# Rescheduling of the RG-LRU block pipeline on ScalarE and VectorE, with a second gelu buffer and a separate buffer for the gated input

A Trainium2 kernel in raw Bass, reviewed for correctness before it was run.

## The reference

~~~python
import math
import jax, jax.numpy as jnp
from jax import lax
import numpy as np
D_MODEL = 2048
BATCH = 1
SEQ = 256
DEPTH = 2
CHUNK = 64
N_MIXERS = 2
HEAD_DIM = 64
N_HEADS = D_MODEL // HEAD_DIM
N_KV_HEADS = N_HEADS // 8
GROUP = N_HEADS // N_KV_HEADS
WINDOW = 128
WINDOW_CHUNKS = WINDOW // CHUNK
QKV_DIM = (N_HEADS + 2 * N_KV_HEADS) * HEAD_DIM
ROPE_THETA = 10000.0
LRU_WIDTH = D_MODEL
GATE_BLOCKS = 8
GATE_BLOCK_W = LRU_WIDTH // GATE_BLOCKS
CONV_WIDTH = 4
LRU_C = 8.0
D_FF = 4 * D_MODEL
NORM_EPS = 1e-6
NEG_INF = -1e30
kernel_name = "hybrid_swa_sink_rglru_sqrelu_trunk"
def rms_norm(x, g):
    xf = x.astype(jnp.float32)
    y = xf * lax.rsqrt(jnp.mean(xf * xf, axis=-1, keepdims=True) + NORM_EPS)
    return (y * g.astype(jnp.float32)).astype(x.dtype)
def rope(x, pos):
    half = x.shape[-1] // 2
    freqs = ROPE_THETA ** (-jnp.arange(half, dtype=jnp.float32) / half)
    ang = pos[:, None] * freqs[None, :]
    cos = jnp.cos(ang)[None, :, None, :]
    sin = jnp.sin(ang)[None, :, None, :]
    xf = x.astype(jnp.float32)
    x1, x2 = xf[..., :half], xf[..., half:]
    out = jnp.concatenate([x1 * cos - x2 * sin, x2 * cos + x1 * sin], axis=-1)
    return out.astype(x.dtype)
def swa_sink_attention(h, w_qkv, b_qkv, sinks, w_o, b_o):
    B, S, _ = h.shape
    nc = S // CHUNK
    qkv = h @ w_qkv + b_qkv
    q = qkv[..., : N_HEADS * HEAD_DIM].reshape(B, S, N_HEADS, HEAD_DIM)
    k = qkv[..., N_HEADS * HEAD_DIM: (N_HEADS + N_KV_HEADS) * HEAD_DIM].reshape(B, S, N_KV_HEADS, HEAD_DIM)
    v = qkv[..., (N_HEADS + N_KV_HEADS) * HEAD_DIM:].reshape(B, S, N_KV_HEADS, HEAD_DIM)
    pos = jnp.arange(S, dtype=jnp.float32)
    q = rope(q, pos)
    k = rope(k, pos)
    qb = q.reshape(B, nc, CHUNK, N_KV_HEADS, GROUP, HEAD_DIM)
    pad = ((0, 0), (WINDOW_CHUNKS - 1, 0), (0, 0), (0, 0), (0, 0))
    kp = jnp.pad(k.reshape(B, nc, CHUNK, N_KV_HEADS, HEAD_DIM), pad)
    vp = jnp.pad(v.reshape(B, nc, CHUNK, N_KV_HEADS, HEAD_DIM), pad)
    k_band = jnp.concatenate([kp[:, j:j + nc] for j in range(WINDOW_CHUNKS)], axis=2)
    v_band = jnp.concatenate([vp[:, j:j + nc] for j in range(WINDOW_CHUNKS)], axis=2)
    key_chunk = (jnp.arange(nc)[:, None] - (WINDOW_CHUNKS - 1)
                 + (jnp.arange(WINDOW_CHUNKS * CHUNK) // CHUNK)[None, :])
    valid = (key_chunk >= 0)[None, :, None, None, None, :]
    scale = 1.0 / math.sqrt(HEAD_DIM)
    scores = jnp.einsum('bcqkgd,bcskd->bckgqs', qb.astype(jnp.float32),
                        k_band.astype(jnp.float32)) * scale
    scores = jnp.where(valid, scores, NEG_INF)
    sink = sinks.astype(jnp.float32).reshape(N_KV_HEADS, GROUP)[None, None, :, :, None, None]
    sink = jnp.broadcast_to(sink, scores.shape[:-1] + (1,))
    probs = jax.nn.softmax(jnp.concatenate([scores, sink], axis=-1), axis=-1)[..., :-1]
    out = jnp.einsum('bckgqs,bcskd->bcqkgd', probs.astype(v.dtype), v_band)
    out = out.reshape(B, S, N_HEADS * HEAD_DIM)
    return out @ w_o + b_o
def rglru_block(h, w_in, b_in, conv_w, conv_b, gate_a_w, gate_a_b, gate_x_w, gate_x_b, lam, w_out, b_out):
    B, S, _ = h.shape
    proj = h @ w_in + b_in
    y_br = jax.nn.gelu(proj[..., :LRU_WIDTH], approximate=True)
    x_br = proj[..., LRU_WIDTH:]
    xp = jnp.pad(x_br, ((0, 0), (CONV_WIDTH - 1, 0), (0, 0)))
    xc = conv_b
    for tap in range(CONV_WIDTH):
        xc = xc + xp[:, tap:tap + S] * conv_w[tap]
    xh = xc.reshape(B, S, GATE_BLOCKS, GATE_BLOCK_W)
    r = jax.nn.sigmoid((jnp.einsum('bsnd,nde->bsne', xh, gate_a_w).reshape(B, S, LRU_WIDTH)
                        + gate_a_b).astype(jnp.float32))
    i = jax.nn.sigmoid((jnp.einsum('bsnd,nde->bsne', xh, gate_x_w).reshape(B, S, LRU_WIDTH)
                        + gate_x_b).astype(jnp.float32))
    log_a = -LRU_C * r * jax.nn.softplus(-lam.astype(jnp.float32))
    a = jnp.exp(log_a)
    mult = jnp.sqrt(-jnp.expm1(2.0 * log_a))
    u = mult * (i * xc.astype(jnp.float32))
    def step(carry, inp):
        a_t, u_t = inp
        carry = a_t * carry + u_t
        return carry, carry
    h0 = jnp.zeros((B, LRU_WIDTH), jnp.float32)
    _, hs = lax.scan(step, h0, (jnp.swapaxes(a, 0, 1), jnp.swapaxes(u, 0, 1)))
    hs = jnp.swapaxes(hs, 0, 1).astype(h.dtype)
    return (hs * y_br) @ w_out + b_out
def sqrelu_mlp(h, w_up, w_down):
    return jnp.square(jax.nn.relu(h @ w_up)) @ w_down
def setup_inputs(seed: int = 0) -> dict:
    key = jax.random.key(seed)
    ks = iter(jax.random.split(key, 32))
    n_a = (DEPTH + N_MIXERS - 1) // N_MIXERS
    n_b = DEPTH // N_MIXERS
    f32 = jnp.float32
    def nrm(shape, fan_in):
        return jax.random.normal(next(ks), shape, f32) * (fan_in ** -0.5)
    def small(shape, s=0.01):
        return jax.random.normal(next(ks), shape, f32) * s
    x = jax.random.normal(next(ks), (BATCH, SEQ, D_MODEL), f32)
    mix_norm = 1.0 + small((DEPTH, D_MODEL), 0.05)
    mlp_norm = 1.0 + small((DEPTH, D_MODEL), 0.05)
    final_norm = 1.0 + small((D_MODEL,), 0.05)
    a_w_qkv = nrm((n_a, D_MODEL, QKV_DIM), D_MODEL)
    a_b_qkv = small((n_a, QKV_DIM))
    a_sinks = jax.random.normal(next(ks), (n_a, N_HEADS), f32) * 0.5
    a_w_o = nrm((n_a, N_HEADS * HEAD_DIM, D_MODEL), N_HEADS * HEAD_DIM)
    a_b_o = small((n_a, D_MODEL))
    b_w_in = nrm((n_b, D_MODEL, 2 * LRU_WIDTH), D_MODEL)
    b_b_in = small((n_b, 2 * LRU_WIDTH))
    b_conv_w = nrm((n_b, CONV_WIDTH, LRU_WIDTH), CONV_WIDTH)
    b_conv_b = small((n_b, LRU_WIDTH))
    b_gate_a_w = nrm((n_b, GATE_BLOCKS, GATE_BLOCK_W, GATE_BLOCK_W), GATE_BLOCK_W)
    b_gate_a_b = small((n_b, LRU_WIDTH))
    b_gate_x_w = nrm((n_b, GATE_BLOCKS, GATE_BLOCK_W, GATE_BLOCK_W), GATE_BLOCK_W)
    b_gate_x_b = small((n_b, LRU_WIDTH))
    u = jax.random.uniform(next(ks), (n_b, LRU_WIDTH), f32, 0.9, 0.999)
    base = u ** (1.0 / LRU_C)
    b_lambda = jnp.log(base) - jnp.log1p(-base)
    b_w_out = nrm((n_b, LRU_WIDTH, D_MODEL), LRU_WIDTH)
    b_b_out = small((n_b, D_MODEL))
    mlp_w_up = nrm((DEPTH, D_MODEL, D_FF), D_MODEL)
    mlp_w_down = nrm((DEPTH, D_FF, D_MODEL), D_FF)
    return {"x": x, "mix_norm": mix_norm, "mlp_norm": mlp_norm, "final_norm": final_norm,
            "a_w_qkv": a_w_qkv, "a_b_qkv": a_b_qkv, "a_sinks": a_sinks, "a_w_o": a_w_o, "a_b_o": a_b_o,
            "b_w_in": b_w_in, "b_b_in": b_b_in, "b_conv_w": b_conv_w, "b_conv_b": b_conv_b,
            "b_gate_a_w": b_gate_a_w, "b_gate_a_b": b_gate_a_b, "b_gate_x_w": b_gate_x_w,
            "b_gate_x_b": b_gate_x_b, "b_lambda": b_lambda, "b_w_out": b_w_out, "b_b_out": b_b_out,
            "mlp_w_up": mlp_w_up, "mlp_w_down": mlp_w_down}
def reference(x, mix_norm, mlp_norm, final_norm, a_w_qkv, a_b_qkv, a_sinks, a_w_o, a_b_o,
              b_w_in, b_b_in, b_conv_w, b_conv_b, b_gate_a_w, b_gate_a_b, b_gate_x_w, b_gate_x_b,
              b_lambda, b_w_out, b_b_out, mlp_w_up, mlp_w_down):
    h = x
    for layer in range(DEPTH):
        j = layer // N_MIXERS
        hn = rms_norm(h, mix_norm[layer])
        if layer % N_MIXERS == 0:
            mix = swa_sink_attention(hn, a_w_qkv[j], a_b_qkv[j], a_sinks[j], a_w_o[j], a_b_o[j])
        else:
            mix = rglru_block(hn, b_w_in[j], b_b_in[j], b_conv_w[j], b_conv_b[j],
                              b_gate_a_w[j], b_gate_a_b[j], b_gate_x_w[j], b_gate_x_b[j],
                              b_lambda[j], b_w_out[j], b_b_out[j])
        h = h + mix
        h = h + sqrelu_mlp(rms_norm(h, mlp_norm[layer]), mlp_w_up[layer], mlp_w_down[layer])
    return rms_norm(h, final_norm)
_drawn_inputs = setup_inputs
def setup_inputs(seed=0):
    import zlib
    import numpy as np
    out = dict(_drawn_inputs(seed))
    spreads = {}
    factors = {'a_b_qkv': 3.539,
     'a_sinks': 8.0,
     'a_b_o': 3.611,
     'b_b_in': 3.978,
     'b_conv_b': 3.937,
     'b_gate_a_b': 64.0,
     'b_gate_x_b': 29.208,
     'b_b_out': 8.0}
    for name, (base, spread) in spreads.items():
        noise = np.random.default_rng([zlib.crc32(name.encode()), seed]).standard_normal(out[name].shape)
        drawn = base * np.exp(spread * noise) if base else spread * noise
        out[name] = __import__('jax').numpy.asarray(drawn.astype(out[name].dtype))
    for name, factor in factors.items():
        out[name] = (out[name] * factor).astype(out[name].dtype)
    return out
~~~

## The kernel before

This version passed the check below.

Parts that the change does not touch are left out, as marked.

~~~python
from contextlib import ExitStack, contextmanager
import numpy as np
import concourse.bass as bass
from concourse import mybir
F32 = mybir.dt.float32
F32R = mybir.dt.float32r
ALU = mybir.AluOpType
ACT = mybir.ActivationFunctionType
AX_X = mybir.AxisListType.X
PART = 128
TOK = 256
D = 2048
KT = D // PART
HEADS = 32
KV_HEADS = 4
HD = 64
D_FF = 4 * D
GROUPS = D_FF // D
GATE_BLOCKS = 8
TAPS = 4
EPS = 1e-6
NEG_BIG = -1e30 * 8.0
SCALE = HD ** -0.5
CH_KT = 4
PAIR_N = 256
CHUNKS = KT // CH_KT
SLOTS = 2 * CHUNKS
Q_QKV = (HEADS + 2 * KV_HEADS) * HD // 512
Q_WO = D // 512
Q_MLP = GROUPS * 2 * (D // 512)
Q_IN = 2 * D // 512
QB_QKV = 0
QB_WO = QB_QKV + Q_QKV
QB_MLP0 = QB_WO + Q_WO
QB_IN = QB_MLP0 + Q_MLP
QB_OUT = QB_IN + Q_IN
QB_MLP1 = QB_OUT + Q_WO
QUADS = QB_MLP1 + Q_MLP
PAIRS = D // PAIR_N
MID_ATT = 0
MID_MLP0 = MID_ATT + PAIRS
MID_LRU = MID_MLP0 + GROUPS * PAIRS
MID_MLP1 = MID_LRU + PAIRS
VEC = {}
# ... lines 45 to 50 left out
VEC_N = _at
def late_done(q):
    return q * SLOTS + 7
class Count:
# ... lines 55 to 60 left out
    def value(self):
        return self.fixed if self.moving is None else self.moving + self.fixed
@contextmanager
def repeat(eng, start, stop, count=None, per_turn=0):
    if count is None:
        with eng.Fori(start, stop) as i:
            yield i
        return
    fixed, moving = count.fixed, count.moving
    with eng.Fori(start, stop) as i:
        turn = (i - start) * per_turn if start else i * per_turn
        count.moving = turn if moving is None else moving + turn
        yield i
        assert count.fixed - fixed == per_turn, (count.fixed - fixed, per_turn)
    count.moving = moving
    count.fixed = fixed + (stop - start) * per_turn
def build(nc, x_l, vec_d, const_d, w_qkv, w_o, w_in, ga_w, gx_w, w_out, w_up, w_down, out_l):
# ... lines 78 to 87 left out
    with ctx:
        def sb(name, shape, dt=F32, at=ctx):
            return at.enter_context(nc.sbuf_tensor(name, shape, dt))
        def sem(name):
            return ctx.enter_context(nc.semaphore(name))
# ... lines 93 to 103 left out
        rstd = sb("rstd", [PART, TOK])
        rms = sb("rms", [PART, TOK])
        vec = sb("vec", [PART, VEC_N])
        const = sb("const", [PART, 768])
        ones = sb("ones", [PART, PART])
        eps = sb("eps", [PART, 1])
        cos, sin = const[:, 0:TOK], const[:, TOK:2 * TOK]
        swap, ident = const[:, 512:640], const[:, 640:768]
        att = ExitStack()
        kpad = sb("kpad", [PART, 2, KV_HEADS, 2, 320], F32R, att)
        vcur = sb("vcur", [PART, 2, 4, 192], F32R, att)
        vraw = sb("vraw", [PART, KV_HEADS, 4, HD], F32, att)
        qz = sb("qz", [PART, 2, 4, 192], F32R, att)
        pt = sb("pt", [PART, 2, 2, 512], F32R, att)
        att.close()
        gate_hi = sb("gate_hi", [PART, 4, PAIR_N], F32R)
        gate_lo = sb("gate_lo", [PART, 4, PAIR_N], F32R)
        xc_split = sb("xc_split", [PART, 2, 2, TOK], F32R)
        gate_raw = sb("gate_raw", [PART, 4, PAIR_N])
        y = sb("y", [PART, 2, TOK])
        ys = sb("ys", [PART, 2, TOK])
        gelu = sb("gelu", [PART, 2, TOK])
        xb = sb("xb", [PART, 2, TOK + TAPS - 1])
        xc = sb("xc", [PART, 2, TOK])
        g_r = sb("g_r", [PART, 2, TOK])
        root_t = sb("root_t", [PART, 2, TOK])
        g_i = sb("g_i", [PART, 2, TOK])
        a_exp = sb("a_exp", [PART, 2, TOK])
        th = sb("th", [PART, 2, TOK])
        decay = sb("decay", [PART, 2, TOK])
        lru = sb("lru", [PART, 12, KT])
        hf = h[:, :, :].rearrange("p k t -> p (k t)")
        prob = hf[:, 0:1024]
        vt = hf[:, 1040:1680].rearrange("p (b t) -> p b t", b=2)
        qa = hf[:, 1680:2192].rearrange("p (b t) -> p b t", b=2)
        qb = hf[:, 2192:2704].rearrange("p (b t) -> p b t", b=2)
        kswap = hf[:, 2704:3216].rearrange("p (b t) -> p b t", b=2)
        stat = hf[:, 3216:3280]
        s_max, s_neg, s_sink, s_esink, s_sum, s_den, s_rden = (stat[:, 8 * i:8 * i + 8] for i in range(7))
        neg_sinks = hf[:, 3280:3344]
        ps = ctx.enter_context(nc.psum_tensor("ps", [PART, 4, 512], F32))
        aux = ctx.enter_context(nc.psum_tensor("aux", [PART, 4, 512], F32))
        x0, xs, x3 = aux[:, 0, :], aux[:, 1:3, :], aux[:, 3, :]
        raw_loaded = [sem(f"raw_loaded{i}") for i in range(SLOTS)]
        vec_loaded, const_loaded = sem("vec_loaded"), sem("const_loaded")
        x_loaded = [sem(f"x_loaded{i}") for i in range(4)]
        x_again = sem("x_again")
        hi_ready, lo_ready, wts_used = sem("hi_ready"), sem("lo_ready"), sem("wts_used")
        half_copied, psum_free = sem("half_copied"), sem("psum_free")
        h_ready, xn_hi, xn_ready = sem("h_ready"), sem("xn_hi"), sem("xn_ready")
        sq_ready, acc_ready = sem("sq_ready"), sem("acc_ready")
        consts_set = sem("consts_set")
        stats_done, rms_ready = sem("stats_done"), sem("rms_ready")
        dve_step, act_step = sem("dve_step"), sem("act_step")
        relu_ready, squared = sem("relu_ready"), sem("squared")
        mid_hi, mid_ready = sem("mid_hi"), sem("mid_ready")
        zeros_set = sem("zeros_set")
        rope_in, rotated, rot_read, roped = sem("rope_in"), sem("rotated"), sem("rot_read"), sem("roped")
        kswapped, k_hi, k_ready = sem("kswapped"), sem("k_hi"), sem("k_ready")
        vt_ready, v_transposed, v_read = sem("vt_ready"), sem("v_transposed"), sem("v_read")
        vcur_hi, vcur_ready = sem("vcur_hi"), sem("vcur_ready")
        q_hi, q_ready, scored = sem("q_hi"), sem("q_ready"), sem("scored")
        max_ready, exp_done, probs_ready = sem("max_ready"), sem("exp_done"), sem("probs_ready")
        transposed, pt_hi, pt_ready = sem("transposed"), sem("pt_hi"), sem("pt_ready")
        att_done, att_out_hi = sem("att_done"), sem("att_out_hi")
        gate_loaded, gate_hi_ready, gate_ready = sem("gate_loaded"), sem("gate_hi_ready"), sem("gate_ready")
        gates_done, y_scaled, gelu_ready = sem("gates_done"), sem("y_scaled"), sem("gelu_ready")
        sig_done, decay_in, root_done = sem("sig_done"), sem("decay_in"), sem("root_done")
        y_ready, y_sq, z_ready, y_tanh = sem("y_ready"), sem("y_sq"), sem("z_ready"), sem("y_tanh")
        x_scaled, xb_ready, tap_ready, gated = sem("x_scaled"), sem("xb_ready"), sem("tap_ready"), sem("gated")
        xc_ready, xc_hi, xc_lo = sem("xc_ready"), sem("xc_hi"), sem("xc_lo")
        scanned, lru_out, lru_hi = sem("scanned"), sem("lru_out"), sem("lru_hi")
        lam_abs, lam_exp = sem("lam_abs"), sem("lam_exp")
        hg_ready, final_ready, stored = sem("hg_ready"), sem("final_ready"), sem("stored")
        def col(name, i):
            return vec[:, bass.ds(VEC[name] + i, 1)]
        def bc2(ap):
            return ap.unsqueeze(1).to_broadcast([PART, 2, TOK])
        def h_pair(j):
            return h[:, bass.ds(j * 2, 2), :]
        block = ctx.enter_context(nc.Block())
        @block.sync
        def _(sp):
            def load(q, half_i, s, view, row_tile, column):
                if not (isinstance(q, int) and q == 0):
                    sp.wait_ge(lo_ready, (q - 1) * SLOTS + half_i * CHUNKS + s + 1)
                slot = half_i * CHUNKS + s
                sp.dma_start(w_raw[:, slot, :, :],
                             view[:, bass.ds(row_tile + s * CH_KT, CH_KT), bass.ds(column, PAIR_N)]
                             ).then_inc(raw_loaded[slot], 16)
            def load_quad(q, view, row_tile, column, column_b=None):
                for s in range(CHUNKS):
                    load(q, 0, s, view, row_tile, column)
                for s in range(CHUNKS):
                    load(q, 1, s, view, row_tile, column + PAIR_N if column_b is None else column_b)
            sp.dma_start(vec[:, :], vec_d).then_inc(vec_loaded, 16)
            for s in range(CHUNKS):
# ... lines 201 to 216 left out
            def load_lru(n):
                load_quad(n + QB_IN, in_v, 0, n * PAIR_N, n * PAIR_N + D)
                if not isinstance(n, int):
                    sp.wait_ge(gate_ready, n)
                sp.dma_start(gate_raw[:, 0:2, :], ga_v[:, bass.ds(n * 2, 2), :]).then_inc(gate_loaded, 16)
                sp.dma_start(gate_raw[:, 2:4, :], gx_v[:, bass.ds(n * 2, 2), :]).then_inc(gate_loaded, 16)
            load_lru(0)
            with sp.Fori(1, GATE_BLOCKS) as n:
                load_lru(n)
            with sp.Fori(0, Q_WO) as i:
# ... lines 227 to 243 left out
        def _(act):
            step = Count(act_step)
            def split_hi(q, half_i, s, used=None):
                slot = half_i * CHUNKS + s
                act.wait_ge(raw_loaded[slot], (q + 1) * 16)
                if used is not None:
                    act.wait_ge(wts_used, used)
                elif not (isinstance(q, int) and q == 0 and half_i == 0):
                    act.wait_ge(wts_used, (q * 2 + half_i - 1) * CHUNKS + s + 1)
                nc.scalar.activation(w_hi[:, s, :, :], w_raw[:, slot, :, :], ACT.Copy).then_inc(hi_ready, 1)
            def next_hi(q, half_i, s):
                split_hi(q, 1, s) if half_i == 0 else split_hi(q + 1, 0, s)
            def copy_half(q, half_i, bias=None, done=None):
                act.wait_ge(wts_used, (q * 2 + half_i + 1) * CHUNKS if done is None else done)
                if not (isinstance(q, int) and q == 0 and half_i == 0):
                    act.wait_ge(psum_free, q * 2 + half_i)
                src = ps[:, 2 * half_i:2 * half_i + 2, TOK:2 * TOK]
                if bias is None:
                    nc.scalar.activation(half[:, :, :], src, ACT.Copy).then_inc(half_copied, 1)
                    return
# ... lines 264 to 281 left out
            def residual(q, half_i, j, bias=None, norm=None, done=None):
                copy_half(q, half_i, bias, done)
                if norm is not None:
                    n, gain = norm
                    norm_operand(j, j + (8 * (n - 1) + 1), gain)
# ... lines 287 to 387 left out
            def up_step(q, half_i, j, relus, norm=None):
                for s in range(3):
                    next_hi(q, half_i, s)
                if norm is not None:
                    root(norm)
                copy_half(q, half_i)
# ... lines 394 to 420 left out
            def gate_sigmoids(n):
# ... lines 422 to 425 left out
                for b in range(2):
                    last = nc.scalar.activation(g_i[:, b, :], aux[:, 1, b * TOK:(b + 1) * TOK], ACT.Sigmoid,
                                                bias=col("gx_b", n * 2 + b))
                last.then_inc(sig_done, 1)
# ... lines 430 to 434 left out
            def decay_exp(n):
                for b in range(2):
                    last = nc.scalar.activation(a_exp[:, b, :], g_r[:, b, :], ACT.Exp,
                                                scale=lru[:, 0, bass.ds(n * 2 + b, 1)])
                last.then_inc(decay_in, 1)
            def y_bias_and_square(n):
                act.wait_ge(y_scaled, n + 1)
                if not (isinstance(n, int) and n == 0):
                    act.wait_ge(gelu_ready, n)
                for b in range(2):
                    last = nc.scalar.activation(y[:, b, :], u[:, b, :], ACT.Identity, bias=col("b_in", n * 2 + b))
                last.then_inc(y_ready, 1)
                act.wait_ge(y_ready, n + 1)
                nc.scalar.activation(ys[:, :, :], y[:, :, :], ACT.Square, scale=0.044715 ** 0.5).then_inc(y_sq, 1)
            def y_tanh_step(n):
                act.wait_ge(z_ready, n + 1)
                nc.scalar.activation(ys[:, :, :], ys[:, :, :], ACT.Tanh, scale=0.7978845608028654).then_inc(y_tanh, 1)
            def roots(n):
                act.wait_ge(decay_in, n + 1)
                nc.scalar.activation(root_t[:, :, :], th[:, :, :], ACT.Sqrt).then_inc(root_done, 1)
            def lru_split_hi(n):
                act.wait_ge(lru_out, n + 1)
                nc.scalar.activation(mid[:, 0, bass.ds(n * 2, 2), :], v[:, :, :], ACT.Copy).then_inc(lru_hi, 1)
            def gate_split_hi(n):
                act.wait_ge(gate_loaded, (n + 1) * 32)
                if not (isinstance(n, int) and n == 0):
                    act.wait_ge(gates_done, n)
                nc.scalar.activation(gate_hi[:, :, :], gate_raw[:, :, :], ACT.Copy).then_inc(gate_hi_ready, 1)
            def conv_first_tap(n):
                act.wait_ge(x_scaled, n + 1)
                for b in range(2):
                    last = nc.scalar.activation(xb[:, b, TAPS - 1:], u[:, b, :], ACT.Identity,
                                                bias=col("b_in", n * 2 + (KT + b)))
                last.then_inc(xb_ready, 1)
                act.wait_ge(xb_ready, n + 1)
                for b in range(2):
                    last = nc.scalar.activation(xc[:, b, :], xb[:, b, 0:TOK], ACT.Identity,
                                                bias=col("conv_b", n * 2 + b), scale=col("conv_w", n * 2 + b))
                last.then_inc(tap_ready, 1)
            def xc_split_hi(n):
                act.wait_ge(xc_ready, n + 1)
                nc.scalar.activation(xc_split[:, 0, :, :], xc[:, :, :], ACT.Copy).then_inc(xc_hi, 1)
            def lru_quad(q, n, before, recur):
                if before:
                    conv_first_tap(n - 1)
                next_hi(q, 0, 0)
                if recur:
                    roots(n - 2)
                if isinstance(n, int) and n == 0:
                    act.wait_ge(lam_abs, 1)
                    nc.scalar.activation(lru[:, 3, :], lru[:, 2, :], ACT.Exp, scale=-1.0).then_inc(lam_exp, 1)
                    root(2)
                next_hi(q, 0, 1)
                if before:
                    xc_split_hi(n - 1)
                next_hi(q, 0, 2)
                copy_half(q, 0)
                next_hi(q, 0, 3)
                if recur:
                    lru_split_hi(n - 2)
                y_bias_and_square(n)
                next_hi(q, 1, 0)
                if before:
                    gate_sigmoids(n - 1)
                gate_split_hi(n)
                if before:
                    decay_tanh(n - 1)
                y_tanh_step(n)
                next_hi(q, 1, 1)
                if before:
                    decay_exp(n - 1)
                next_hi(q, 1, 2)
                copy_half(q, 1)
                next_hi(q, 1, 3)
            lru_quad(QB_IN, 0, False, False)
            lru_quad(QB_IN + 1, 1, True, False)
            with act.Fori(2, GATE_BLOCKS) as n:
                lru_quad(n + QB_IN, n, True, True)
            q, n = QB_OUT, GATE_BLOCKS - 1
            conv_first_tap(n)
            next_hi(q, 0, 0)
            xc_split_hi(n)
            roots(n - 1)
            next_hi(q, 0, 1)
            lru_split_hi(n - 1)
            next_hi(q, 0, 2)
            gate_sigmoids(n)
            decay_tanh(n)
            decay_exp(n)
            roots(n)
            lru_split_hi(n)
            late_hi(q)
            residual(q, 0, 0, ("b_out", 0), (3, "mlp1"), late_done(q))
# ... lines 528 to 531 left out
            last = mlp(QB_MLP1, 3, "mlp1", GROUPS * PAIRS)
            def final_step(q, half_i, j, more=True):
                if more:
                    for s in range(3):
# ... lines 536 to 551 left out
            nc.scalar.activation(rms[:, 0:1], eps[:, :], ACT.Sqrt)
            final_step(last + 3, 1, 7, False)
            root(4)
        @block.vector
        def _(dve):
            step = Count(dve_step)
            def then(ins):
                step.up(ins)
                dve.wait_ge(dve_step, step.value)
            def split_lo(q, half_i, s):
                slot = half_i * CHUNKS + s
# ... lines 563 to 565 left out
            def next_lo(q, half_i, s):
                split_lo(q, 1, s) if half_i == 0 else split_lo(q + 1, 0, s)
            def add_halves(q, half_i):
                dve.wait_ge(half_copied, q * 2 + half_i + 1)
# ... lines 570 to 574 left out
            def inverse_root(n):
                dve.wait_ge(rms_ready, n + 1)
                then(nc.vector.reciprocal(rstd[:, :], rms[:, :]))
                then(nc.vector.memset(acc[:, :, :], 0.0))
            def norm_operand(j, ready, gain):
                dve.wait_ge(xn_hi, ready + 8)
# ... lines 581 to 588 left out
            def residual(q, half_i, j, norm=None):
                add_halves(q, half_i)
                add = nc.vector.tensor_tensor(h_pair(j), h_pair(j), u[:, :, :], ALU.add)
                if norm is not None:
                    n, gain = norm
                    add.then_inc(h_ready, 1)
                    norm_operand(j, j + (8 * (n - 1) + 1), gain)
            def residual_step(q, half_i, j, norm=None):
# ... lines 597 to 599 left out
                next_lo(q, half_i, 3)
            then(nc.vector.memset(acc[:, :, :], 0.0))
            dve.wait_ge(vec_loaded, 16)
            for s in range(CHUNKS):
# ... lines 604 to 617 left out
            def scale_and_bias(q, half_i, tile, out_a, out_b):
                add_halves(q, half_i)
                then(nc.vector.tensor_tensor(u[:, :, :], u[:, :, :], bc2(rstd[:, :]), ALU.mult))
                nc.vector.tensor_scalar(out_a, u[:, 0, :], col(tile[0], tile[1]), None, ALU.add)
                return nc.vector.tensor_scalar(out_b, u[:, 1, :], col(tile[0], tile[1] + 1), None, ALU.add)
            def rope_input(q, half_i, j):
                scale_and_bias(q, half_i, ("b_qkv", j * 2), u[:, 0, :], u[:, 1, :]).then_inc(rope_in, 1)
            def rope(n):
                dve.wait_ge(rotated, n + 1)
                nc.vector.tensor_tensor(qb, x3.rearrange("p (b t) -> p b t", b=2), bc2(sin), ALU.mult
                                        ).then_inc(rot_read, 1)
                then(nc.vector.tensor_tensor(qa, u[:, :, :], bc2(cos), ALU.mult))
                nc.vector.tensor_tensor(qa, qa, qb, ALU.add).then_inc(roped, 1)
            def q_split_lo(j):
# ... lines 632 to 636 left out
            def softmax_max(j):
                dve.wait_ge(scored, j + 1)
                first = xs.rearrange("p b (t a c x) -> p b t a c x", t=2, a=2, c=2)
                then(nc.vector.memset(first[0:HD, :, 0, :, 0, :], NEG_BIG))
                then(nc.vector.reduce_max(s_max, xs.rearrange("p b (m k) -> p (b m) k", k=PART), AX_X))
                then(nc.vector.scalar_tensor_tensor(s_neg, in0=s_max, scalar=-SCALE,
                                                    in1=neg_sinks[:, bass.ds(j * 8, 8)], op0=ALU.mult, op1=ALU.min))
                nc.vector.tensor_tensor(s_sink, vec[:, bass.ds(VEC["sinks"] + j * 8, 8)], s_neg, ALU.add
# ... lines 645 to 673 left out
            rope(0)
            then(nc.vector.memset(vt[:, :, 0:HD], 0.0))
            dve.wait_ge(k_hi, 1)
            kv = kpad[:, :, :, :, HD:HD + TOK].rearrange("p h (b s) a t -> p h b s a t", s=2)
# ... lines 678 to 695 left out
            next_lo(1, 0, 3)
            then(nc.vector.tensor_scalar(neg_sinks, vec[:, VEC["sinks"]:VEC["sinks"] + 64], -1.0, None, ALU.mult))
            next_lo(1, 1, 0)
            next_lo(1, 1, 1)
# ... lines 700 to 717 left out
            def attention_step(q, half_i, j):
# ... lines 719 to 721 left out
                next_lo(q, half_i, 3)
            with repeat(dve, 2, Q_QKV, step, 14) as q:
                attention_step(q, 0, q * 2 - 3)
                attention_step(q, 1, q * 2 - 2)
# ... lines 726 to 736 left out
            def up_step(q, half_i, j, relus, norm=None):
                for s in range(3):
                    next_lo(q, half_i, s)
                if norm is not None:
                    inverse_root(norm)
                add_halves(q, half_i)
# ... lines 743 to 776 left out
            def softplus_of_minus_lambda():
                lam = vec[:, VEC["lam"]:VEC["lam"] + KT]
                r = [lru[:, i, :] for i in range(12)]
                then(nc.vector.tensor_scalar(r[4], lam, -1.0, None, ALU.mult))
                nc.vector.tensor_tensor(r[2], lam, r[4], ALU.max).then_inc(lam_abs, 1)
                dve.wait_ge(lam_exp, 1)
                then(nc.vector.tensor_scalar(r[5], r[3], 2.0, None, ALU.add))
                then(nc.vector.reciprocal(r[6], r[5]))
                then(nc.vector.tensor_tensor(r[7], r[3], r[6], ALU.mult))
                then(nc.vector.tensor_tensor(r[8], r[7], r[7], ALU.mult))
                then(nc.vector.tensor_scalar(r[9], r[8], 1.0 / 17, None, ALU.mult))
                for k in (15, 13, 11, 9, 7, 5, 3):
                    then(nc.vector.scalar_tensor_tensor(r[9], in0=r[9], scalar=1.0 / k, in1=r[8],
                                                        op0=ALU.add, op1=ALU.mult))
                then(nc.vector.scalar_tensor_tensor(r[10], in0=r[9], scalar=1.0, in1=r[7],
                                                    op0=ALU.add, op1=ALU.mult))
                then(nc.vector.tensor_scalar(r[11], r[4], 0.0, 0.5, ALU.max, ALU.mult))
                then(nc.vector.tensor_tensor(r[11], r[11], r[10], ALU.add))
                nc.vector.tensor_scalar(lru[:, 0, :], r[11], -16.0, None, ALU.mult)
                then(nc.vector.tensor_scalar(lru[:, 1, :], r[11], 8.0, None, ALU.mult))
            def gate_input(n):
                dve.wait_ge(sig_done, n + 1)
                nc.vector.tensor_tensor(g_i[:, :, :], g_i[:, :, :], xc[:, :, :], ALU.mult).then_inc(gated, 1)
            def decay_terms(n):
                dve.wait_ge(decay_in, n + 1)
                then(nc.vector.scalar_tensor_tensor(decay[:, :, :], in0=a_exp[:, :, :], scalar=1.0,
                                                    in1=th[:, :, :], op0=ALU.add, op1=ALU.mult))
                then(nc.vector.tensor_scalar(decay[:, :, :], decay[:, :, :], -1.0, 1.0, ALU.mult, ALU.add))
            def recurrence(n):
                dve.wait_ge(root_done, n + 1)
                then(nc.vector.scalar_tensor_tensor(a_exp[:, :, :], in0=a_exp[:, :, :], scalar=1.0,
                                                    in1=root_t[:, :, :], op0=ALU.add, op1=ALU.mult))
                then(nc.vector.tensor_tensor(g_i[:, :, :], g_i[:, :, :], a_exp[:, :, :], ALU.mult))
                for b in range(2):
                    ins = nc.vector.tensor_tensor_scan(v[:, b, :], decay[:, b, :], g_i[:, b, :], 0.0,
                                                       ALU.mult, ALU.add)
                ins.then_inc(scanned, 1)
            def recurrent_output(n):
                dve.wait_ge(scanned, n + 1)
                nc.vector.scalar_tensor_tensor(v[:, :, :], in0=v[:, :, :], scalar=0.5, in1=gelu[:, :, :],
                                               op0=ALU.mult, op1=ALU.mult).then_inc(lru_out, 1)
            def gelu_argument(n):
                dve.wait_ge(y_sq, n + 1)
                nc.vector.scalar_tensor_tensor(ys[:, :, :], in0=ys[:, :, :], scalar=1.0, in1=y[:, :, :],
                                               op0=ALU.add, op1=ALU.mult).then_inc(z_ready, 1)
            def gelu_product(n, outs):
                dve.wait_ge(y_tanh, n + 1)
                if outs is not None:
                    dve.wait_ge(lru_out, outs)
                nc.vector.scalar_tensor_tensor(gelu[:, :, :], in0=ys[:, :, :], scalar=1.0, in1=y[:, :, :],
                                               op0=ALU.add, op1=ALU.mult).then_inc(gelu_ready, 1)
            def lru_split_lo(n):
                dve.wait_ge(lru_hi, n + 1)
                nc.vector.tensor_tensor(mid[:, 1, bass.ds(n * 2, 2), :], v[:, :, :],
                                        mid[:, 0, bass.ds(n * 2, 2), :].bitcast(F32), ALU.subtract
                                        ).then_inc(mid_ready, 1)
            def gate_split_lo(n):
                dve.wait_ge(gate_hi_ready, n + 1)
                nc.vector.tensor_tensor(gate_lo[:, :, :], gate_raw[:, :, :], gate_hi[:, :, :].bitcast(F32),
                                        ALU.subtract).then_inc(gate_ready, 1)
            def scaled(q, half_i):
                add_halves(q, half_i)
                return nc.vector.tensor_tensor(u[:, :, :], u[:, :, :], bc2(rstd[:, :]), ALU.mult)
            def conv(n):
                dve.wait_ge(tap_ready, n + 1)
                for tap in range(1, TAPS):
                    for b in range(2):
                        last = nc.vector.scalar_tensor_tensor(
                            xc[:, b, :], in0=xb[:, b, tap:tap + TOK], scalar=col("conv_w", n * 2 + (b + tap * KT)),
                            in1=xc[:, b, :], op0=ALU.mult, op1=ALU.add)
                    if tap < TAPS - 1:
                        then(last)
                last.then_inc(xc_ready, 1)
            def xc_split_lo(n):
                dve.wait_ge(xc_hi, n + 1)
                nc.vector.tensor_tensor(xc_split[:, 1, :, :], xc[:, :, :], xc_split[:, 0, :, :].bitcast(F32),
                                        ALU.subtract).then_inc(xc_lo, 1)
            def lru_quad(q, n, before, recur):
                next_lo(q, 0, 0)
                if before:
                    conv(n - 1)
                if isinstance(n, int) and n == 0:
                    softplus_of_minus_lambda()
                    then(nc.vector.memset(xb[:, :, 0:TAPS - 1], 0.0))
                    inverse_root(2)
                next_lo(q, 0, 1)
                if before:
                    xc_split_lo(n - 1)
                if recur:
                    recurrence(n - 2)
                next_lo(q, 0, 2)
                if recur:
                    recurrent_output(n - 2)
                if before:
                    gelu_product(n - 1, n - 1 if recur else None)
                scaled(q, 0).then_inc(y_scaled, 1)
                next_lo(q, 0, 3)
                if recur:
                    lru_split_lo(n - 2)
                gelu_argument(n)
                next_lo(q, 1, 0)
                gate_split_lo(n)
                if before:
                    gate_input(n - 1)
                next_lo(q, 1, 1)
                next_lo(q, 1, 2)
                scaled(q, 1).then_inc(x_scaled, 1)
                next_lo(q, 1, 3)
                if before:
                    decay_terms(n - 1)
            lru_quad(QB_IN, 0, False, False)
            lru_quad(QB_IN + 1, 1, True, False)
            with repeat(dve, 2, GATE_BLOCKS, step, 6) as n:
                lru_quad(n + QB_IN, n, True, True)
            q, n = QB_OUT, GATE_BLOCKS - 1
            next_lo(q, 0, 0)
            conv(n)
            xc_split_lo(n)
            recurrence(n - 1)
            recurrent_output(n - 1)
            gelu_product(n, n)
            next_lo(q, 0, 1)
            lru_split_lo(n - 1)
            next_lo(q, 0, 2)
            gate_input(n)
            decay_terms(n)
            recurrence(n)
            recurrent_output(n)
            lru_split_lo(n)
            next_lo(q, 0, 3)
            residual(q, 0, 0, (3, "mlp1"))
            residual_step(q, 1, 1, (3, "mlp1"))
            with dve.Fori(1, Q_WO) as i:
                residual_step(i + QB_OUT, 0, i * 2, (3, "mlp1"))
                residual_step(i + QB_OUT, 1, i * 2 + 1, (3, "mlp1"))
            last = mlp(QB_MLP1, 3, "mlp1", GROUPS * PAIRS)
            def final_step(q, half_i, j, more=True):
                if more:
                    for s in range(3):
                        next_lo(q, half_i, s)
                add_halves(q, half_i)
                nc.vector.tensor_tensor(h_pair(j), h_pair(j), u[:, :, :], ALU.add).then_inc(h_ready, 1)
                dve.wait_ge(sq_ready, j + 33)
                sum_squares().then_inc(acc_ready, 1)
                if more:
                    next_lo(q, half_i, 3)
            with dve.Fori(0, 3) as i:
                final_step(i + last, 0, i * 2)
                final_step(i + last, 1, i * 2 + 1)
            final_step(last + 3, 0, 6)
            final_step(last + 3, 1, 7, False)
            inverse_root(4)
            dve.wait_ge(hg_ready, PAIRS)
# ... lines 930 to 934 left out
        def _(pe):
            def products(q, half_i, s, operand, ready_sem, ready):
                pe.wait_ge(lo_ready, (q * 2 + half_i) * CHUNKS + s + 1)
                if s == 0 and not (isinstance(q, int) and q == 0):
                    pe.wait_ge(psum_free, q * 2 + half_i - 1)
                pe.wait_ge(ready_sem, ready + 2 * s + 2)
                for b in range(2):
                    bank = ps[:, 2 * half_i + b, :]
                    for k in range(CH_KT):
                        kt = s * CH_KT + k
                        cols = slice(b * PART, b * PART + PART)
                        nc.tensor.matmul(bank[:, :], w_hi[:, s, k, cols], operand[:, :, kt, :],
                                         start=kt == 0, stop=False)
                        last = nc.tensor.matmul(bank[:, TOK:2 * TOK], w_lo[:, s, k, cols], operand[:, 0, kt, :],
                                                start=False, stop=kt == KT - 1)
                last.then_inc(wts_used, 1)
            def pair(q, half_i, operand, ready_sem, ready, between=None):
# ... lines 952 to 958 left out
            def three(out, hi_w, lo_w, hi_x, lo_x, first, last):
                nc.tensor.matmul(out, hi_w, hi_x, start=first, stop=False)
                nc.tensor.matmul(out, hi_w, lo_x, start=False, stop=False)
                return nc.tensor.matmul(out, lo_w, hi_x, start=False, stop=last)
            def stats(n):
                pe.wait_ge(acc_ready, 8 * (n + 1))
                nc.tensor.matmul(x3[:, 0:TOK], ones[:, :], acc[:, 0, :], start=True, stop=False)
                nc.tensor.matmul(x3[:, 0:TOK], ones[:, :], acc[:, 1, :], start=False, stop=True
                                 ).then_inc(stats_done, 1)
            def rotate(n):
                pe.wait_ge(rope_in, n + 1)
                nc.tensor.matmul(x3, swap, u[:, :, :], start=True, stop=True).then_inc(rotated, 1)
            def transpose_v():
                pe.wait_ge(vt_ready, 1)
# ... lines 973 to 977 left out
            def scores(j, g):
                pe.wait_ge(q_ready, j + 1)
                if isinstance(j, int) and j == 0:
                    pe.wait_ge(v_read, 1)
                    pe.wait_ge(k_ready, 1)
                else:
                    pe.wait_ge(pt_ready, j)
                for b in range(2):
# ... lines 986 to 1003 left out
            def attend(j, g):
                pe.wait_ge(pt_ready, j + 1)
                pe.wait_ge(vcur_ready, g + 1)
                if not (isinstance(j, int) and j == 0):
                    pe.wait_ge(mid_ready, j)
                for c in range(4):
                    out = x0.rearrange("p (b t) -> p b t", b=2)[:, :, c * HD:(c + 1) * HD]
                    for a in range(2):
                        v_cols = slice(HD, 3 * HD) if a == 0 else slice(0, 2 * HD)
                        p_cols = slice(a * TOK + c * HD, a * TOK + (c + 1) * HD)
                        last = three(out, vcur[:, 0, c, v_cols], vcur[:, 1, c, v_cols],
# ... lines 1015 to 1026 left out
            def after2(j, g, g_before):
                if g_before is not None:
                    attend(j - 1, g_before)
                scores(j, g)
            def attention_pair(q, half_i, j, g, g_before):
                pair(q, half_i, *qkv, {1: lambda: after1(j, g_before is not None), 2: lambda: after2(j, g, g_before)})
            attention_pair(1, 1, 0, 0, None)
            with pe.Fori(2, Q_QKV) as q:
# ... lines 1035 to 1044 left out
            att = (mid, mid_ready, MID_ATT)
            late_quad(QB_WO, att, {(0, 1): lambda: after1(PAIRS - 1, True),
                                   (0, 2): lambda: after2(PAIRS - 1, KV_HEADS - 1, KV_HEADS - 1),
                                   (1, 2): last_heads})
# ... lines 1049 to 1098 left out
def kernel(**inputs):
# ... lines 1100 to 1114 left out
    args = [nc.dram_tensor(n, v.shape, mybir.dt.from_np(v.dtype), kind="ExternalInput").ap()
            for n, v in arrays.items()]
    out = nc.dram_tensor("out_l", (PART, KT, TOK), F32, kind="ExternalOutput").ap()
# ... lines 1118 to 1122 left out
~~~

## The change

The change reorders the per-block work of the RG-LRU layer so that VectorE and ScalarE wait less on each other. The gelu product now finishes inside its own block. The recurrence of block n-2 moves to the second half of the quad, with the next block's gate product between the scans and their consumer. To allow this, `gelu` gets two parities, the gated input moves from `g_i` into its own tile `driven`, and the VectorE loop is unrolled by two so that the parity is a Python constant.

~~~diff
--- before.py
+++ after.py
@@ -121,14 +121,15 @@
         xc_split = sb("xc_split", [PART, 2, 2, TOK], F32R)
         gate_raw = sb("gate_raw", [PART, 4, PAIR_N])
         y = sb("y", [PART, 2, TOK])
         ys = sb("ys", [PART, 2, TOK])
-        gelu = sb("gelu", [PART, 2, TOK])
+        gelu = sb("gelu", [PART, 2, 2, TOK])
         xb = sb("xb", [PART, 2, TOK + TAPS - 1])
         xc = sb("xc", [PART, 2, TOK])
         g_r = sb("g_r", [PART, 2, TOK])
         root_t = sb("root_t", [PART, 2, TOK])
         g_i = sb("g_i", [PART, 2, TOK])
+        driven = sb("driven", [PART, 2, TOK])
         a_exp = sb("a_exp", [PART, 2, TOK])
         th = sb("th", [PART, 2, TOK])
         decay = sb("decay", [PART, 2, TOK])
         lru = sb("lru", [PART, 12, KT])
@@ -169,9 +170,9 @@
         gate_loaded, gate_hi_ready, gate_ready = sem("gate_loaded"), sem("gate_hi_ready"), sem("gate_ready")
         gates_done, y_scaled, gelu_ready = sem("gates_done"), sem("y_scaled"), sem("gelu_ready")
         sig_done, decay_in, root_done = sem("sig_done"), sem("decay_in"), sem("root_done")
         y_ready, y_sq, z_ready, y_tanh = sem("y_ready"), sem("y_sq"), sem("z_ready"), sem("y_tanh")
-        x_scaled, xb_ready, tap_ready, gated = sem("x_scaled"), sem("xb_ready"), sem("tap_ready"), sem("gated")
+        x_scaled, xb_ready, tap_ready = sem("x_scaled"), sem("xb_ready"), sem("tap_ready")
         xc_ready, xc_hi, xc_lo = sem("xc_ready"), sem("xc_hi"), sem("xc_lo")
         scanned, lru_out, lru_hi = sem("scanned"), sem("lru_out"), sem("lru_hi")
         lam_abs, lam_exp = sem("lam_abs"), sem("lam_exp")
         hg_ready, final_ready, stored = sem("hg_ready"), sem("final_ready"), sem("stored")
@@ -489,18 +490,18 @@
                     xc_split_hi(n - 1)
                 next_hi(q, 0, 2)
                 copy_half(q, 0)
                 next_hi(q, 0, 3)
-                if recur:
-                    lru_split_hi(n - 2)
                 y_bias_and_square(n)
                 next_hi(q, 1, 0)
+                y_tanh_step(n)
                 if before:
                     gate_sigmoids(n - 1)
                 gate_split_hi(n)
                 if before:
                     decay_tanh(n - 1)
-                y_tanh_step(n)
+                if recur:
+                    lru_split_hi(n - 2)
                 next_hi(q, 1, 1)
                 if before:
                     decay_exp(n - 1)
                 next_hi(q, 1, 2)
@@ -795,9 +796,9 @@
                 nc.vector.tensor_scalar(lru[:, 0, :], r[11], -16.0, None, ALU.mult)
                 then(nc.vector.tensor_scalar(lru[:, 1, :], r[11], 8.0, None, ALU.mult))
             def gate_input(n):
                 dve.wait_ge(sig_done, n + 1)
-                nc.vector.tensor_tensor(g_i[:, :, :], g_i[:, :, :], xc[:, :, :], ALU.mult).then_inc(gated, 1)
+                then(nc.vector.tensor_tensor(driven[:, :, :], g_i[:, :, :], xc[:, :, :], ALU.mult))
             def decay_terms(n):
                 dve.wait_ge(decay_in, n + 1)
                 then(nc.vector.scalar_tensor_tensor(decay[:, :, :], in0=a_exp[:, :, :], scalar=1.0,
                                                     in1=th[:, :, :], op0=ALU.add, op1=ALU.mult))
@@ -805,26 +806,26 @@
             def recurrence(n):
                 dve.wait_ge(root_done, n + 1)
                 then(nc.vector.scalar_tensor_tensor(a_exp[:, :, :], in0=a_exp[:, :, :], scalar=1.0,
                                                     in1=root_t[:, :, :], op0=ALU.add, op1=ALU.mult))
-                then(nc.vector.tensor_tensor(g_i[:, :, :], g_i[:, :, :], a_exp[:, :, :], ALU.mult))
-                for b in range(2):
-                    ins = nc.vector.tensor_tensor_scan(v[:, b, :], decay[:, b, :], g_i[:, b, :], 0.0,
+                then(nc.vector.tensor_tensor(driven[:, :, :], driven[:, :, :], a_exp[:, :, :], ALU.mult))
+                for b in range(2):
+                    ins = nc.vector.tensor_tensor_scan(v[:, b, :], decay[:, b, :], driven[:, b, :], 0.0,
                                                        ALU.mult, ALU.add)
                 ins.then_inc(scanned, 1)
-            def recurrent_output(n):
+            def recurrent_output(n, parity):
                 dve.wait_ge(scanned, n + 1)
-                nc.vector.scalar_tensor_tensor(v[:, :, :], in0=v[:, :, :], scalar=0.5, in1=gelu[:, :, :],
+                nc.vector.scalar_tensor_tensor(v[:, :, :], in0=v[:, :, :], scalar=0.5, in1=gelu[:, parity, :, :],
                                                op0=ALU.mult, op1=ALU.mult).then_inc(lru_out, 1)
             def gelu_argument(n):
                 dve.wait_ge(y_sq, n + 1)
                 nc.vector.scalar_tensor_tensor(ys[:, :, :], in0=ys[:, :, :], scalar=1.0, in1=y[:, :, :],
                                                op0=ALU.add, op1=ALU.mult).then_inc(z_ready, 1)
-            def gelu_product(n, outs):
+            def gelu_product(n, parity, reused):
                 dve.wait_ge(y_tanh, n + 1)
-                if outs is not None:
-                    dve.wait_ge(lru_out, outs)
-                nc.vector.scalar_tensor_tensor(gelu[:, :, :], in0=ys[:, :, :], scalar=1.0, in1=y[:, :, :],
+                if reused:
+                    dve.wait_ge(lru_out, n - 1)
+                nc.vector.scalar_tensor_tensor(gelu[:, parity, :, :], in0=ys[:, :, :], scalar=1.0, in1=y[:, :, :],
                                                op0=ALU.add, op1=ALU.mult).then_inc(gelu_ready, 1)
             def lru_split_lo(n):
                 dve.wait_ge(lru_hi, n + 1)
                 nc.vector.tensor_tensor(mid[:, 1, bass.ds(n * 2, 2), :], v[:, :, :],
@@ -850,59 +851,58 @@
             def xc_split_lo(n):
                 dve.wait_ge(xc_hi, n + 1)
                 nc.vector.tensor_tensor(xc_split[:, 1, :, :], xc[:, :, :], xc_split[:, 0, :, :].bitcast(F32),
                                         ALU.subtract).then_inc(xc_lo, 1)
-            def lru_quad(q, n, before, recur):
-                next_lo(q, 0, 0)
+            def lru_quad(q, n, parity, before, recur):
                 if before:
                     conv(n - 1)
+                next_lo(q, 0, 0)
                 if isinstance(n, int) and n == 0:
                     softplus_of_minus_lambda()
                     then(nc.vector.memset(xb[:, :, 0:TAPS - 1], 0.0))
                     inverse_root(2)
-                next_lo(q, 0, 1)
                 if before:
                     xc_split_lo(n - 1)
+                next_lo(q, 0, 1)
+                next_lo(q, 0, 2)
+                scaled(q, 0).then_inc(y_scaled, 1)
+                next_lo(q, 0, 3)
+                gelu_argument(n)
+                next_lo(q, 1, 0)
                 if recur:
                     recurrence(n - 2)
-                next_lo(q, 0, 2)
+                if before:
+                    gate_input(n - 1)
                 if recur:
-                    recurrent_output(n - 2)
-                if before:
-                    gelu_product(n - 1, n - 1 if recur else None)
-                scaled(q, 0).then_inc(y_scaled, 1)
-                next_lo(q, 0, 3)
+                    recurrent_output(n - 2, parity)
+                gate_split_lo(n)
+                gelu_product(n, parity, recur)
+                next_lo(q, 1, 1)
                 if recur:
                     lru_split_lo(n - 2)
-                gelu_argument(n)
-                next_lo(q, 1, 0)
-                gate_split_lo(n)
-                if before:
-                    gate_input(n - 1)
-                next_lo(q, 1, 1)
                 next_lo(q, 1, 2)
                 scaled(q, 1).then_inc(x_scaled, 1)
                 next_lo(q, 1, 3)
                 if before:
                     decay_terms(n - 1)
-            lru_quad(QB_IN, 0, False, False)
-            lru_quad(QB_IN + 1, 1, True, False)
-            with repeat(dve, 2, GATE_BLOCKS, step, 6) as n:
-                lru_quad(n + QB_IN, n, True, True)
+            lru_quad(QB_IN, 0, 0, False, False)
+            lru_quad(QB_IN + 1, 1, 1, True, False)
+            with repeat(dve, 1, GATE_BLOCKS // 2, step, 14) as two:
+                lru_quad(two * 2 + QB_IN, two * 2, 0, True, True)
+                lru_quad(two * 2 + (QB_IN + 1), two * 2 + 1, 1, True, True)
             q, n = QB_OUT, GATE_BLOCKS - 1
+            conv(n)
             next_lo(q, 0, 0)
-            conv(n)
             xc_split_lo(n)
             recurrence(n - 1)
-            recurrent_output(n - 1)
-            gelu_product(n, n)
+            recurrent_output(n - 1, 0)
             next_lo(q, 0, 1)
             lru_split_lo(n - 1)
             next_lo(q, 0, 2)
             gate_input(n)
             decay_terms(n)
             recurrence(n)
-            recurrent_output(n)
+            recurrent_output(n, 1)
             lru_split_lo(n)
             next_lo(q, 0, 3)
             residual(q, 0, 0, (3, "mlp1"))
             residual_step(q, 1, 1, (3, "mlp1"))
~~~

## The check

The check is the build for the chip, then a run in the instruction-level simulator with its race detector on. The run must end, and the outputs must be finite and agree with the reference within bounds. The ways it can end:

A. it passes
B. a data race: two accesses to the same memory (SBUF, PSUM or DRAM) that nothing orders, a PSUM bank conflict among them
C. a semaphore race: a wait that different increments can meet, or an increment or clear that is not ordered with a wait and can change what the wait sees
D. deadlock or hang: instructions wait on each other for ever, whether the build finds the cycle, the simulator stops, or the run times out
E. NaN or inf turns up in an output or on the way
F. wrong values: finite, but they differ from the reference by more than the check allows
G. a read of memory that was never written or still holds another tile's data, or an access out of bounds
H. the build refuses the kernel: no space, an operand or instruction that the hardware rules do not allow, or a check of the builder such as low-precision accumulation
I. the chip stops the program with an error

## The review, before the run

Least trusted place: `driven` on VectorE. It has one copy. In quad n the order is now `recurrence(n - 2)`, `gate_input(n - 1)`, `recurrent_output(n - 2, parity)`.

The recurrence ends with two `tensor_tensor_scan` instructions that read `driven[:, b, :]`. The second increments `scanned`, and nothing in `recurrence` waits for it. `gate_input(n - 1)` then waits only for `sig_done >= n` and writes all of `driven`. The wait `dve.wait_ge(scanned, n + 1)` sits in `recurrent_output`, after that write.

Could `sig_done` imply the scans are over? It comes from `gate_sigmoids(n-1)`, after the gate matmuls, which need `xc_lo`. VectorE raised `xc_lo` before the recurrence. ScalarE's wait on `lru_out` in `lru_split_hi(n-2)` now comes after the sigmoids. So no semaphore path runs from the scans to the overwrite.

First occurrence: `two = 1`, n = 2, where the scans of block 0 meet `gate_input(1)`. It repeats for n = 2 to 7. The tail is safe, because `recurrent_output(n - 1, 0)` waits before `gate_input(n)`.

Only VectorE program order remains. The Trainium skill's VectorE page says the drain does not make same-engine read-after-write safe; it does not settle write-after-read. The kernel itself guards that case: `gelu_product` waits on `lru_out` solely because an earlier VectorE instruction reads `gelu`. A detector that wants a wait there will want one here. With strictly ordered execution the values would still be right.

Checked and found safe:
- **`driven`, read after write:** `gate_input` uses `then`, so its result is complete before the next quad's recurrence.
- **`g_i`:** `gate_input(n-2)` finishes before VectorE raises `xc_lo`, which reaches ScalarE through `gates_done` before the next sigmoids.
- **`a_exp`:** `decay_exp(n-1)` follows `lru_split_hi(n-2)`, whose `lru_out >= n-1` comes after the recurrence.
- **`decay`:** `decay_terms(n-1)` runs after the `scanned` wait in `recurrent_output`.
- **`th`:** `decay_terms(n-2)` precedes `conv(n-1)`, and ScalarE waits for `xc_ready` before `decay_tanh(n-1)`.
- **`root_t`:** `roots(n-2)` follows the previous quad's `lru_out` wait.
- **`v`:** the next scans come after `lru_split_lo` and the `then` waits of `decay_terms`.
- **`gelu`:** block n writes parity n mod 2 and, up to block 6, it is read two quads later. The reuse wait is `lru_out >= n-1`. The tail uses 0 for block 6 and 1 for block 7.
- **`y`, `ys`:** `y_bias_and_square(n)` waits for `gelu_ready >= n`, now met in quad n-1.
- **`xc`, `xb`, `u`:** `x_scaled`, `tap_ready`, `xc_ready` and `y_sq` still order them.

Step counts: one steady quad has 2 from `conv`, 2 from `recurrence`, 1 from `gate_input` and 2 from `decay_terms`, so 7. Two quads make 14, matching `repeat(..., step, 14)`. The old total of 6 shows `add_halves` adds none. Trips 1 to 3 cover n = 2 to 7. `lru_out` and `gelu_ready` each reach 8.

Deadlock: weight splits keep their order on both engines. `y_tanh_step(n)` needs only `gelu_argument(n)`, which needs only earlier ScalarE work. `gate_input` needs the gate matmuls, whose `xc_lo` and weights are issued first. `lru_split_hi(n-2)` needs `recurrent_output`, which follows the sigmoids it depends on. No cycle shows. The PE gate code is not shown, which leaves a little doubt.

Space: 2 KiB each for `gelu` and `driven`. The LRU tiles grow from about 39 to 43 KiB per partition and overlay the closed attention tiles, which took 44 KiB, so the high-water mark should not move.

Shapes: `gelu[:, parity, :, :]` and `driven` match the [128, 2, 256] operands. Both are written before they are read. The arithmetic is unchanged. No wait on `gated` is visible.

Chances: A 0.36, B 0.55, C 0.01, D 0.03, E 0.005, F 0.01, G 0.01, H 0.02, I 0.005.

Forecast: B.

## The result

The version failed with a data race.

~~~text
RaceCondition: Single-core race (core 0)
WRITE(driven) without proper synchronization with prior op READ(driven) which is DVE instruction #856, but this WRITE is only synchronized with DVE instructions through #855.
Prior Instruction I-4964 : DVE TensorScalarPtr wait:S[dve_step]>=R[DVE_tmp_4961] out=[dt.float32@v_set:[[512, 128], [1, 256]]] in=[dt.float32@decay_set:[[512, 128], [1, 256]], 0, dt.float32@driven_set:[[512, 128], [1, 256]]] op0=AluOpType.mult reverse0=False op1=AluOpType.add reverse1=False apply_transpose=False is_tensor_scalar_addr=False is_scalar_tensor_tensor=True is_tensor_tensor_scan=True negate_second_output=False 
Current Instruction I-4967 : DVE TensorTensor wait:S[sig_done]>=R[DVE_tmp_4852] out=[dt.float32@driven_set:[[512, 128], [1, 512]]] in=[dt.float32@g_i_set:[[512, 128], [1, 512]], dt.float32@xc_set:[[512, 128], [1, 512]]] op=AluOpType.mult  update:S[dve_step]++1
~~~

## The repair

A later version passed the same check. Against the failing version:

~~~diff
--- before.py
+++ after.py
@@ -864,22 +864,21 @@
                     xc_split_lo(n - 1)
                 next_lo(q, 0, 1)
                 next_lo(q, 0, 2)
                 scaled(q, 0).then_inc(y_scaled, 1)
                 next_lo(q, 0, 3)
                 gelu_argument(n)
                 next_lo(q, 1, 0)
                 if recur:
                     recurrence(n - 2)
+                    recurrent_output(n - 2, parity)
                 if before:
                     gate_input(n - 1)
-                if recur:
-                    recurrent_output(n - 2, parity)
                 gate_split_lo(n)
                 gelu_product(n, parity, recur)
                 next_lo(q, 1, 1)
                 if recur:
                     lru_split_lo(n - 2)
                 next_lo(q, 1, 2)
                 scaled(q, 1).then_inc(x_scaled, 1)
                 next_lo(q, 1, 3)
                 if before:
~~~

## Why

The fault is the order of three calls in VectorE's `lru_quad`: `recurrence(n - 2)`, then `gate_input(n - 1)`, then `recurrent_output(n - 2, parity)`. The new tile `driven` has one copy, shared by consecutive blocks.

`recurrence(n - 2)` multiplies `driven` by `a_exp` under `then`, so VectorE waits for that product. It then issues two `tensor_tensor_scan` instructions that read `driven[:, b, :]`. Only the second carries `ins.then_inc(scanned, 1)`, and `recurrence` returns without waiting for it.

The next instruction is the write in `gate_input(n - 1)`: `then(nc.vector.tensor_tensor(driven[:, :, :], g_i[:, :, :], xc[:, :, :], ALU.mult))`. Its `then` waits after the write, not before it. The only wait in front is `sig_done`. The wait that covers the scans, `dve.wait_ge(scanned, n + 1)`, is the first line of `recurrent_output`, which runs after the overwrite.

`sig_done` cannot stand in for it. ScalarE raises it in `gate_sigmoids(n - 1)`. As far as the printed code shows, nothing leading there waits on the scans: VectorE issues `xc_split_lo(n - 1)` before the recurrence, and ScalarE's wait on `lru_out` comes after the sigmoids.

The message matches. The prior instruction is a scan reading `driven_set`. It waits on `dve_step`, the wait left by the `then` before it, and prints no update. That makes it the `b = 0` scan, since the `b = 1` scan would show the `scanned` increment. The current instruction is the TensorTensor from `g_i` and `xc` into `driven`, waiting on `sig_done` alone. VectorE is known to be complete through #855, and the scan is #856. By code order #855 is the product that the `then` waited for, though the message does not name it. The `b = 1` scan also reads `driven` after that point and is just as uncovered, but the report names only one pair.

In code order the hazard exists for n = 2 to 7, every quad with `recur` set. The register-held wait values show that the instructions lie in the loop. The message does not say on which trip, or in which half of the unrolled body, the detector stopped.

The repair moves `recurrent_output(n - 2, parity)` directly behind `recurrence(n - 2)`. Its wait on `scanned >= n - 1` now precedes `gate_input(n - 1)` on the same engine, so the second scan is known to be finished before the overwrite. The increment sits on the second scan only, and the passing run shows that the detector accepts it for both. This cures the fault: a wait on completion of the reads now stands before the write, and no check is relaxed. The removed second `if recur:` is the old place of the same call. Every other line of the repair is unchanged context.

The tail never had the fault: `recurrent_output(n - 1, 0)` already ran before `gate_input(n)`. The kernel before the change also called `recurrent_output(n - 2)` ahead of `gate_input(n - 1)`.

The `gelu` parities, the unroll by two and the step count of 14 have nothing to do with it. The ScalarE reordering matters only in that it puts the wait on `lru_out` behind the sigmoids, as said above. All four are kept in the version that passed.

Another cure would be `dve.wait_ge(scanned, n)` at the head of `gate_input(n)` for n of 1 and above, or two copies of `driven` (neither was run, and whether SBUF has room for the second copy is not shown). No run shows what the repair costs in time.

## On a chip

The evidence does not show harm on a chip. The Trainium skill's VectorE page describes a drain after each operation, but says that an operation that is not held starts earlier, and its measured stale results are read-after-write, so this write-after-read is left open. No run on a chip is shown.

## The review in hindsight

The review named the tile, the three calls in order and the missing wait, and chose the right letter. The deciding step was to place the wait against the write: "The wait `dve.wait_ge(scanned, n + 1)` sits in `recurrent_output`, after that write." It then closed the one escape by asking whether `sig_done` could imply that the scans were over.

It kept 0.36 on a pass because it was unsure whether VectorE program order counts as ordering. The kernel's own habit was good evidence there: `gelu_product` waits on `lru_out` only for an earlier VectorE read of `gelu`, and the review used that.

Its list of safe places is consistent with the result. The repaired version changes only the call order and passes the same check, so the step count of 14, the `gelu` parities, the space and the absence of deadlock hold there.

## What to carry to other kernels

When calls are reordered to fill an engine's idle time, note for each call which waits it carries for its neighbours; a wait at the head of a consumer may also be what protects a buffer from the next producer. For a single-copy buffer, find the wait that stands between the last read and the next write, even when both are on one engine. Here the race detector did not take VectorE program order as ordering a scan's read before the next write. A wait placed after the write, such as the one `then` adds, does not protect an earlier reader.
